# A change to a kernel

A Trainium2 kernel in raw Bass. Each change is traced through the code before it is run; then its result is given, and at the end why.

## The inputs

From the reference program:

~~~python
D_MODEL = 1024
BATCH = 1
SEQ = 1024
DEPTH = 2
N_MIXERS = 2
N_A_LAYERS = (DEPTH + 1) // 2
N_B_LAYERS = DEPTH // 2
A_HEADS = 16
A_HEAD_DIM = 64
A_WIDTH = A_HEADS * A_HEAD_DIM
DILATION_PAIRS = ((128, 1), (512, 4), (2048, 16))
N_DIL = len(DILATION_PAIRS)
A_QBLOCK = 128
A_IN_COLS = N_DIL * 3 * A_WIDTH + A_WIDTH
SSM_INNER = 2 * D_MODEL
SSM_HEAD_DIM = 64
SSM_HEADS = SSM_INNER // SSM_HEAD_DIM
SSM_STATE = 128
SSM_GROUPS = 4
SSM_CONV = 5
SSM_CHUNK = 128
SSM_CONV_DIM = SSM_INNER + 2 * SSM_GROUPS * SSM_STATE
SSM_IN_COLS = SSM_INNER + SSM_CONV_DIM + 2 * SSM_HEADS
DEEPNORM_ALPHA = (2 * DEPTH) ** 0.25
DEEPNORM_BETA = (8 * DEPTH) ** -0.25
LN_EPS = 1e-5
RMS_EPS = 1e-5
kernel_name = "hybrid_dilated_attn_ssd_encoder"
_drawn_inputs = setup_inputs
def setup_inputs(seed: int = 0) -> dict:
    key = jax.random.key(seed)
    ks = jax.random.split(key, 20)
    f32 = jnp.float32
    nrm = lambda k, shape, scale: jax.random.normal(k, shape, f32) * scale
    x = jax.random.normal(ks[0], (BATCH, SEQ, D_MODEL), f32)
    c = jax.random.normal(ks[1], (BATCH, D_MODEL), f32)
    ada_w = nrm(ks[2], (DEPTH, D_MODEL, 3 * D_MODEL), D_MODEL ** -0.5)
    ada_b = nrm(ks[3], (DEPTH, 3 * D_MODEL), 0.02)
    ln_g = 1.0 + nrm(ks[4], (DEPTH, D_MODEL), 0.02)
    ln_b = nrm(ks[5], (DEPTH, D_MODEL), 0.02)
    a_w_in = nrm(ks[6], (N_A_LAYERS, D_MODEL, A_IN_COLS), D_MODEL ** -0.5)
    a_w_out = nrm(ks[7], (N_A_LAYERS, A_WIDTH, D_MODEL), DEEPNORM_BETA * A_WIDTH ** -0.5)
    b_w_in = nrm(ks[8], (N_B_LAYERS, D_MODEL, SSM_IN_COLS), D_MODEL ** -0.5)
    b_conv_w = nrm(ks[9], (N_B_LAYERS, SSM_CONV, SSM_CONV_DIM), SSM_CONV ** -0.5)
    b_conv_b = nrm(ks[10], (N_B_LAYERS, SSM_CONV_DIM), 0.02)
    dt0 = jnp.exp(jax.random.uniform(ks[11], (N_B_LAYERS, 2, SSM_HEADS), f32,
                                     math.log(1e-3), math.log(1e-1)))
    b_dt_bias = dt0 + jnp.log(-jnp.expm1(-dt0))
    b_a_log = jnp.log(jax.random.uniform(ks[12], (N_B_LAYERS, 2, SSM_HEADS), f32, 1.0, 16.0))
    b_d = 1.0 + nrm(ks[13], (N_B_LAYERS, SSM_HEADS), 0.02)
    b_norm_w = 1.0 + nrm(ks[14], (N_B_LAYERS, SSM_INNER), 0.02)
    b_w_out = nrm(ks[15], (N_B_LAYERS, SSM_INNER, D_MODEL), DEEPNORM_BETA * SSM_INNER ** -0.5)
    return {"x": x, "c": c, "ada_w": ada_w, "ada_b": ada_b, "ln_g": ln_g, "ln_b": ln_b,
            "a_w_in": a_w_in, "a_w_out": a_w_out,
            "b_w_in": b_w_in, "b_conv_w": b_conv_w, "b_conv_b": b_conv_b,
            "b_dt_bias": b_dt_bias, "b_a_log": b_a_log, "b_d": b_d,
            "b_norm_w": b_norm_w, "b_w_out": b_w_out}
def setup_inputs(seed=0):
    import zlib
    import numpy as np
    out = dict(_drawn_inputs(seed))
    spreads = {}
    factors = {'ada_b': 4.64, 'b_conv_b': 8.0, 'b_d': 8.0, 'b_norm_w': 8.0}
    for name, (base, spread) in spreads.items():
        noise = np.random.default_rng([zlib.crc32(name.encode()), seed]).standard_normal(out[name].shape)
        drawn = base * np.exp(spread * noise) if base else spread * noise
        out[name] = __import__('jax').numpy.asarray(drawn.astype(out[name].dtype))
    for name, factor in factors.items():
        out[name] = (out[name] * factor).astype(out[name].dtype)
    return out
~~~

## The kernel

This version passes the check below. Parts that the changes do not touch are left out, as marked.

~~~python
from contextlib import ExitStack
import concourse.bass as bass
from concourse import mybir
F32 = mybir.dt.float32
F32R = mybir.dt.float32r
ALU = mybir.AluOpType
ACT = mybir.ActivationFunctionType
P = 128
SEQ = 1024
D = 1024
KT = D // P
HALF = 512
# ... lines 13 to 55 left out
    for first, last in ((True, False), (False, False), (False, True)):
# ... lines 57 to 72 left out
class Chain:
    def __init__(self, eng, sem, base):
        self.eng, self.sem, self.base, self.n = eng, sem, base, 0
    def link(self, ins):
        self.n += 1
        ins.then_inc(self.sem, 1)
        self.eng.wait_ge(self.sem, self.base + self.n)
def bcast(ap, n):
    return ap.unsqueeze(len(ap.shape)).broadcast_to(list(ap.shape) + [n])
def attention_phase(nc, io, keep):
    with ExitStack() as ctx:
# ... lines 84 to 197 left out
        def programs(block, after):
            @block.sync
            def _(sp):
# ... lines 201 to 329 left out
                for dst, src in ((gate_r, io["gate_row"][0]), (lng_r, io["ln_g"][0]), (lnb_r, io["ln_b"][0])):
                    sp.dma_start(dst, src.partition_broadcast(P)).then_inc(rows_in, 16)
# ... lines 332 to 345 left out
            def _(pool):
                def split_lo(n, slot):
                    pool.wait_ge(hi_done, n + 1)
                    nc.gpsimd.tensor_tensor(w_lo[:, slot].rearrange("p k c -> p (k c)"),
                                            w_raw[:, slot].rearrange("p k c -> p (k c)"),
                                            w_hi[:, slot].rearrange("p k c -> p (k c)").bitcast(F32),
                                            ALU.subtract).then_inc(lo_done, 1)
# ... lines 353 to 358 left out
                def merge(j):
                    pool.wait_ge(num_used, 3 * j + 6)
                    nc.gpsimd.tensor_tensor(wide[:, 0, :], wide[:, 0, :], wide[:, 1, :],
                                            ALU.add).then_inc(g_step, 1)
                    pool.wait_ge(g_step, 2 * j + 1)
                    nc.gpsimd.tensor_tensor(wide[:, 0, :], wide[:, 0, :], wide[:, 2, :],
                                            ALU.add).then_inc(g_step, 1)
# ... lines 366 to 387 left out
                for k in range(KT):
                    n = W_OUT0 + k
                    pool.wait_ge(hi_done, n + 1)
                    nc.gpsimd.tensor_tensor(wo_lo[:, k, :], w_raw[:, n % 2].rearrange("p k c -> p (k c)"),
                                            wo_hi[:, k, :].bitcast(F32), ALU.subtract).then_inc(lo_done, 1)
                pool.wait_ge(rows_in, 48)
                for m in range(MT - 1):
# ... lines 395 to 397 left out
                    nc.gpsimd.tensor_tensor(x1[:, m], x1[:, m], lnb_r, ALU.add).then_inc(out_ready, 1)
# ... lines 399 to 622 left out
            def _(act):
                def split_hi(n, slot, rounds):
                    act.wait_ge(w_in[slot], rounds * 16)
                    if not (isinstance(n, int) and n < 2):
                        act.wait_ge(pp_full, 2 * (n - 2) + 2)
                    nc.scalar.activation(w_hi[:, slot].rearrange("p k c -> p (k c)"),
                                         w_raw[:, slot].rearrange("p k c -> p (k c)"),
                                         ACT.Copy).then_inc(hi_done, 1)
# ... lines 631 to 698 left out
                def shares(j):
                    act.wait_ge(cd_ready, j + 1)
                    flat = cz[:, 0].rearrange("p g i -> p (g i)")
                    nc.scalar.activation(flat, flat, ACT.Exp, scale=-1.0).then_inc(ce_ready, 1)
# ... lines 703 to 706 left out
                nc.scalar.activation(cc[:, 1, :], cc[:, 0, :], ACT.Exp, scale=-1.0).then_inc(c_exp, 1)
# ... lines 708 to 836 left out
            def _(dve):
# ... lines 838 to 869 left out
                def silu(j, unit, half):
                    dve.wait_ge(pp_free, 20 * j + 12 + unit + 3)
                    dst = gate[:].rearrange("p (r i) -> p r i", r=16)[:, :, 32 * half:32 * half + 32]
                    nc.vector.scalar_tensor_tensor(dst, th[:].rearrange("p (r i) -> p r i", r=16), 1.0,
                                                   dst, ALU.add, ALU.mult).then_inc(gate_done, 1)
                def shares(ch, j):
# ... lines 876 to 879 left out
                    nc.vector.tensor_tensor(cz[:, 0], cz[:, 0], over, ALU.subtract).then_inc(cd_ready, 1)
# ... lines 881 to 892 left out
                def weigh_rows(k, acc, src, used):
                    if k == 0:
                        ins = nc.vector.tensor_scalar(acc, src, cond[:, k:k + 1], None, ALU.mult)
                    else:
                        dve.wait_ge(used, k)
                        ins = nc.vector.scalar_tensor_tensor(acc, src, cond[:, k:k + 1], acc, ALU.mult, ALU.add)
# ... lines 899 to 914 left out
                for k in range(KT):
                    if k % 2 == 0:
# ... lines 917 to 919 left out
                        nc.vector.tensor_scalar(h_ring[k % 4], trunk[:, k * D:(k + 1) * D],
                                                mods[:, 0, KT + k:KT + k + 1], mods[:, 0, k:k + 1],
                                                ALU.mult, ALU.add).then_inc(h_made[0], 1)
                    dve.wait_ge(h_made[k % 2], k // 2 + 1)
                    dve.wait_ge(h_hi, k + 1)
                    nc.vector.tensor_tensor(keep["h_lo0"][:, k, :], h_ring[k % 4],
                                            keep["h_hi0"][:, k, :].bitcast(F32), ALU.subtract).then_inc(h_lo, 1)
# ... lines 927 to 984 left out
                def y_rest(m):
                    dve.wait_ge(y_hi_done, m + 1)
                    src = x1[:, m, 0:(PAIRS - 1) * P].rearrange("p (k t) -> p k t", k=PAIRS - 1)
                    nc.vector.tensor_tensor(y_lo[:, m % 2, 0:PAIRS - 1, :], src,
                                            y_hi[:, m % 2, 0:PAIRS - 1, :].bitcast(F32),
                                            ALU.subtract).then_inc(y_lo_done, 1)
# ... lines 991 to 998 left out
                def merge_last(half):
# ... lines 1000 to 1007 left out
                    lc.link(last)
                    for g in (1, 2):
                        lc.link(nc.vector.tensor_tensor(by_g[0][:, 0], by_g[0][:, 0], by_g[0][:, g], ALU.add))
# ... lines 1011 to 1014 left out
                def last_rest(half):
                    dve.wait_ge(last_hi, half + 1)
                    cols = slice(half * HALF, (half + 1) * HALF)
                    nc.vector.tensor_tensor(y_last[:, 1, cols].rearrange("p (m t) -> p m t", m=4),
                                            x1[:, 4 * half:4 * half + 4, (PAIRS - 1) * P:PAIRS * P],
                                            y_last[:, 0, cols].bitcast(F32).rearrange("p (m t) -> p m t", m=4),
                                            ALU.subtract).then_inc(last_lo, 1)
                def normalise(m):
# ... lines 1023 to 1025 left out
                    for n in range(2):
                        ins = nc.vector.tensor_tensor(t[:, n * HALF:(n + 1) * HALF], acc[m % 4][:, n, :],
# ... lines 1028 to 1031 left out
                    nc.vector.scalar_tensor_tensor(t, x_arr[b][:], ALPHA, t, ALU.mult,
                                                   ALU.add).then_inc(t_added, 1)
                    dve.wait_ge(t_added, m + 1)
                    nc.vector.bn_stats(ln_stats[:, 0, :], t[:, 0:HALF])
                    lc.link(nc.vector.bn_stats(ln_stats[:, 1, :], t[:, HALF:D]))
                    lc.link(nc.vector.bn_aggr(ln_mv[:], ln_stats[:].rearrange("p a b -> p (a b)")))
                    if m >= 2:
                        dve.wait_ge(normed, m - 1)
                    nc.vector.tensor_scalar(sd[:, 0:1], ln_mv[:, 1:2], LN_EPS, None,
                                            ALU.add).then_inc(var_ready, 1)
                    dve.wait_ge(root_done, m + 1)
                    lc.link(nc.vector.reciprocal(sd[:, 2:3], sd[:, 1:2]))
# ... lines 1044 to 1046 left out
                    else:
                        nc.vector.tensor_scalar(t, t, ln_mv[:, 0:1], sd[:, 2:3], ALU.subtract,
# ... lines 1049 to 1066 left out
                lc.link(nc.vector.tensor_tensor(t, t, lng_r, ALU.mult))
                dve.wait_ge(out_ready, MT - 1)
                nc.vector.tensor_tensor(t, t, lnb_r, ALU.add).then_inc(out_ready, 1)
# ... lines 1070 to 1082 left out
SH = SSM_INNER // HD
NS = 128
GROUPS = 4
GH = SH // GROUPS
TAPS = 5
CH = SEQ // P
# ... lines 1089 to 1104 left out
def state_space_phase(nc, io, keep, first):
    with ExitStack() as ctx:
# ... lines 1107 to 1112 left out
        GW = GH * HD
        W2 = 2 * SH
# ... lines 1115 to 1136 left out
        xd = sb("xd", [P, 2, 2, GW])
        xw = sb("xw", [P, GW])
        hf = sb("hf", [P, 2, GW])
        with nc.sbuf_tensor("wd2", [P, 2, GW], F32R) as wd2:
            pass
        hb = sb("hb", [P, 2, GW])
        tri = sb("tri", [P, 3, P])
        fac = sb("fac", [P, 8 * CH * GH])
# ... lines 1145 to 1150 left out
        yo_p = ps("yo_p", [P, 2, GW])
        pp = ps("pp_s", [P, 2, HALF])
        fill = ps("fill", [P, HALF])
        bt_bank = ps("bt_p", [P, HALF])
        st_p = ps("st_p", [P, GW])
        yd_p = ps("yd_p", [P, GW])
# ... lines 1157 to 1168 left out
        o_raw = [w_raw[:].rearrange("p k c -> p (k c)"), bt[:].rearrange("p k c -> p (k c)"),
                 hf[:].rearrange("p a c -> p (a c)")]
        gate_r, lng_r, lnb_r = o_raw[0], o_raw[1], th[:].rearrange("p a c -> p (a c)")
        sq = hb[:].rearrange("p a c -> p (a c)").rearrange("p (k c) -> p k c", k=KT)
        sqs = xw[:].rearrange("p (a c) -> p a c", a=4)
        x_arr = [ew[:, b].rearrange("p d w -> p (d w)") for b in range(2)]
        x_new = [us[:].rearrange("p a c -> p (a c)"), hf[:].rearrange("p a c -> p (a c)")]
# ... lines 1176 to 1182 left out
        def acc(m, half):
            return (pp[:, half, :], yo_p[:, half, :], (st_p, fill)[half][:])[m % 3]
        def ps_q(m):
            return (bt_bank, yd_p)[m % 2][:, 0:1]
        CG = CH * GH
        def by_dir(k):
            return fac[:, k * CG:(k + 2) * CG].rearrange("p (c d h) -> p c d h", c=CH, d=2)
        f_shift, f_bias = (fac[:, k * CG:(k + 1) * CG].rearrange("p (c h) -> p c h", c=CH) for k in (0, 1))
        f_dt, f_in, f_tot = by_dir(2), by_dir(4), by_dir(6)
        def by_chunk(ap):
            return ap.rearrange("p (c w) -> p c w", c=CH)
        flat_rw = rw[:].rearrange("p a d h t -> p (a d h t)")
        fac_all = flat_rw[:, 0:GROUPS * 8 * CG].rearrange("p (g k) -> p g k", g=GROUPS)
# ... lines 1196 to 1206 stand in the diff
            return (pp[:, 0, :], pp[:, 1, :], bt_bank[:], st_p[:])[u] if u < 4 else pp[:, u % 2, :]
# ... lines 1208 to 1214 stand in the diff
                 "cb_full cbm_done gconv_done dg_set v_step").split()
        S, START = {}, {}
        for i, n in enumerate(names):
            S[n], START[n] = first["spent"][i] if i < len(first["spent"]) else (sem(n), 2)
        CONSTS = 16 * 7
        const_in, w_in = sem("const_in"), sem("w_in")
# ... lines 1221 to 1226 left out
        dt_full, neg_abs, exped, logged = sem("dt_full"), sem("neg_abs"), sem("exped"), sem("logged")
        a_done, ac_ready, cum_full, cum_ready = (sem("a_done"), sem("ac_ready"), sem("cum_full"),
                                                 sem("cum_ready"))
        row_full, row_done, row_out = sem("row_full"), sem("row_done"), sem("row_out")
        sums_done, in_exped, fac_made, fac_out = (sem("sums_done"), sem("in_exped"), sem("fac_made"),
                                                  sem("fac_out"))
# ... lines 1233 to 1267 left out
        def xw_of(n, k):
            return xd[:, 1, 0, :] if paired(n, k) and k % 2 else xw[:]
        def st_of(n, k):
            return yd_p[:] if paired(n, k) and k % 2 else st_p[:]
        def adds(c):
            return min(max(2 * c - 1, 0), NU)
        def begin(pool):
            for n in names[len(first["spent"]):]:
                pool.sem_inc(S[n], START[n])
        def load_w(sp, n):
            wait(sp, "lo_done", n)
            sp.dma_start(flat(w_raw[:]), io["b_w"][n]).then_inc(w_in, 16)
# ... lines 1280 to 1286 stand in the diff
        def split_lo(pool, n, slot):
            wait(pool, "hi_done", n + 1)
            nc.gpsimd.tensor_tensor(flat(w_lo[:, slot]), flat(w_raw[:]), flat(w_hi[:, slot]).bitcast(F32),
                                    ALU.subtract).then_inc(S["lo_done"], 1)
        def split_hi(act, n, slot):
            act.wait_ge(w_in, 16 * n + 16)
            if not isinstance(n, int) or n > 3:
                wait(act, "pp_full", 2 * n - 2)
            elif n > 1:
                wait(act, "pp_full", n + 1)
            nc.scalar.activation(flat(w_hi[:, slot]), flat(w_raw[:]), ACT.Copy).then_inc(S["hi_done"], 1)
# ... lines 1298 to 1321 left out
        def rest_h(dve, k, half):
            dve.wait_ge(h_hi, KT * half + k + 1)
            nc.vector.tensor_tensor(of_h("h_lo1", k, half), raw[:, k, :], of_h("h_hi1", k, half).bitcast(F32),
                                    ALU.subtract).then_inc(h_lo, 1)
# ... lines 1326 to 1328 left out
        def rest_dt(dve):
            dve.wait_ge(wd_hi_done, 1)
            nc.vector.tensor_tensor(wd_lo, wd, wd_hi.bitcast(F32), ALU.subtract).then_inc(wd_lo_done, 1)
        after = {"begin": begin, "load": load_w, "load_constants": load_constants, "split_lo": split_lo,
                 "split_hi": split_hi, "transpose_x": transpose_x, "modulate": modulate, "round": round_h,
                 "rest": rest_h, "round_dt": round_dt, "rest_dt": rest_dt}
        def programs(block):
            @block.sync
            def _(sp):
                def load_rows(j, c):
                    src = io["cum_rows"][c, :, bass.ds(j, 1)].rearrange("d a h t -> d (a h t)")
                    sp.dma_start(rw[:, c % 2].rearrange("p d h t -> p d (h t)"),
                                 src.partition_broadcast(P)).then_inc(rows_in[c % 2], 16)
                def load_ew(j, c):
                    for half in range(2):
                        src = io["exp_rows"][half, c, :, bass.ds(j, 1)].rearrange("d a k t -> d (a k t)")
                        sp.dma_start(ew[HD * half:HD * half + HD, c % 2],
                                     src.partition_broadcast(HD)).then_inc(ew_in[c % 2], 16)
                def load_fac(n):
                    sp.dma_start(fac[:], io["fac"][bass.ds(n, 1)].rearrange("a p k -> p (a k)")
                                 ).then_inc(fac_in, 16)
                def keep_hb(n, k):
                    wait(sp, "h_ready", NU * n + (k + 1))
# ... lines 1352 to 1359 stand in the diff
                sp.wait_ge(row_done, 4)
                for half in range(2):
# ... lines 1362 to 1374 stand in the diff
                def send(j, i):
                    kt, hf_ = i // 2, i % 2
                    wait(sp, "y_gated", 8 * j + (i + 1))
                    dst = io["yT"][4 * hf_:4 * hf_ + 4, :, bass.ds(4 * j + kt, 1), :]
                    sp.dma_start(dst.rearrange("m p a t -> p m (a t)"),
                                 y[:, kt, HALF * hf_:HALF * hf_ + HALF].rearrange("p (m t) -> p m t", m=4)
# ... lines 1381 to 1413 left out
                def group(j, last):
                    loads = {0: 2, 2: 3} if last else {0: 2, 1: 3, 3: 4, 4: 5, 5: 6, 7: 7}
                    sp.wait_ge(hb_out[0], 48 * j + 48)
                    for c in range(CH):
                        if c in loads:
                            load_w(sp, 10 * j + (XB + loads[c]))
# ... lines 1420 to 1424 left out
                        if c + 2 < CH - 1:
                            if c == 1:
                                sp.wait_ge(hb_out[1], 32 * j + 32)
                            sp.dma_start(hb[:, c % 2, :], io["hb"][c + 2]).then_inc(hb_in[c % 2], 16)
# ... lines 1429 to 1436 left out
                    for i in range(8):
                        if i % 2 == 0:
                            load_w(sp, 10 * j + (XB + 8 + i // 2))
# ... lines 1440 to 1466 left out
                for dst, src in ((gate_r, io["gate_row"]), (lng_r, io["ln_g"]), (lnb_r, io["ln_b"])):
                    sp.dma_start(dst, src[1].partition_broadcast(P)).then_inc(rows_set, 16)
# ... lines 1469 to 1479 left out
            def _(pool):
                def silu(f):
# ... lines 1482 to 1485 left out
                    nc.gpsimd.tensor_tensor(stage[:, f, :], stage[:, f, :], t, ALU.add
                                            ).then_inc(S["silu_done"], 2)
                def inputs(j, c):
                    wait(pool, "yd_full", CH * j + (c - 1))
                    nc.gpsimd.tensor_tensor(per_head(xd[:, c % 2, 0, :]), per_head(x[:, c, :]),
# ... lines 1491 to 1496 left out
                def weights_back(j, c):
# ... lines 1498 to 1500 left out
                    nc.gpsimd.tensor_tensor(rw[:, c % 2, 0], rw[:, c % 2, 1],
                                            cbm[:, c, 1, :].unsqueeze(1).broadcast_to([P, GH, P]),
                                            ALU.mult).then_inc(S["wb_done"], 1)
                def add_states(j, c):
                    wait(pool, "v_done", CH * j + (c + 1))
                    for d in (0, 1):
# ... lines 1507 to 1509 left out
                        nc.gpsimd.tensor_tensor(y_cols(c), y_cols(c),
                                                us[:, d, :].rearrange("p (k t) -> p k t", k=4),
                                                ALU.add).then_inc(S["y_added"], 1)
# ... lines 1513 to 1558 left out
                def sum_squares(n):
# ... lines 1560 to 1562 left out
                    for i, half in enumerate((4, 2)):
                        nc.gpsimd.tensor_tensor(sq[:, 0:half], sq[:, 0:half], sq[:, half:2 * half],
                                                ALU.add).then_inc(sq_step, 1)
                        pool.wait_ge(sq_step, 2 * n + i + 1)
                    if c == 0:
                        if m >= 4:
                            pool.wait_ge(tile_full, m - 3)
                        nc.gpsimd.tensor_tensor(slot, sq[:, 0:1], sq[:, 1:2], ALU.add).then_inc(sq_sum, 1)
                        return
                    nc.gpsimd.tensor_tensor(sq[:, 0:1], sq[:, 0:1], sq[:, 1:2], ALU.add).then_inc(sq_sum, 1)
                    pool.wait_ge(sq_sum, n + 1)
                    nc.gpsimd.tensor_tensor(slot, slot, sq[:, 0:1], ALU.add).then_inc(sq_whole, 1)
                def affine(m):
# ... lines 1576 to 1579 left out
                    nc.gpsimd.tensor_tensor(t, t, lnb_r, ALU.add).then_inc(out_ready, 1)
# ... lines 1581 to 1589 left out
            def _(pe):
# ... lines 1591 to 1596 left out
                def project(par, tile, slot, half, part):
                    if part == 0:
                        wait(pe, "lo_done", tile + 1)
                    for k in (2 * part, 2 * part + 1):
# ... lines 1601 to 1607 left out
                def outputs(j, c):
# ... lines 1609 to 1614 left out
                    for d, hs in ((0, hf), (1, hb)):
                        if (c, d) in ((0, 0), (CH - 1, 1)):
                            continue
                        for kt in range(4):
                            last = nc.tensor.matmul(yo_p[:, d, kt * P:(kt + 1) * P],
# ... lines 1620 to 1626 left out
                    for kt in range(4):
                        for d in range(2):
                            for half in range(2):
                                h = 2 * kt + half
                                last = nc.tensor.matmul(yd_p[HD * half:HD * half + HD, kt * P:(kt + 1) * P],
                                                        xd[:, c % 2, d, h * HD:(h + 1) * HD],
# ... lines 1633 to 1635 left out
                def unstage(n, i):
# ... lines 1637 to 1640 left out
                    for kt in range(4):
                        nc.tensor.transpose(fill[:, kt * P:(kt + 1) * P], stage[:, kt, c0:c0 + P], ident[:])
                    nc.tensor.transpose(bt_p, stage[:, 4, c0:c0 + P], ident[:]).then_inc(S["xu_full"], 1)
                def products(n, b):
# ... lines 1645 to 1647 left out
                    for c in range(4 * b, 4 * b + 4):
                        s, t = (stage[:, f, c * P:(c + 1) * P] for f in (4, 5))
                        last = nc.tensor.matmul(yo_p[:, b, c % 4 * P:(c % 4 + 1) * P], s, t,
                                                start=True, stop=True)
                    last.then_inc(S["cb_full"], 1)
                def project_dt(k, half):
                    for n, (w, h) in enumerate(((wd_hi, "h_hi1"), (wd_hi, "h_lo1"), (wd_lo, "h_hi1"))):
                        last = nc.tensor.matmul((fill, yd_p)[half][0:W2, :], w[:, k, :], of_h(h, k, half),
# ... lines 1656 to 1670 left out
                for k in range(KT):
                    pe.wait_ge(h_lo, KT + k + 1)
                    project_dt(k, 1)
                    project_k(bank(2), 0, 1, k)
                for k in range(KT):
                    project_k(bank(3), 1, 1, k)
# ... lines 1677 to 1697 stand in the diff
                                                           cum[:, c, :], ident[:])
                            last.then_inc(row_full, 1)
                        if u == UB - 1 and part in (1, 2):
                            unstage(0, part - 1)
                pe.wait_ge(sums_done, 1)
                for i in range(2, 8):
# ... lines 1704 to 1709 left out
                def group(j, last):
# ... lines 1711 to 1745 left out
                    for i in range(8):
# ... lines 1747 to 1751 left out
                        for part in range(2):
                            project(i % 2, 10 * j + (XB + f), f % 2, i % 2, part)
                        unstage(j + 1, i)
                        for part in range(2, 4):
                            project(i % 2, 10 * j + (XB + f), f % 2, i % 2, part)
# ... lines 1757 to 1797 left out
            def _(act):
# ... lines 1799 to 1812 left out
                def tanh(tile, f):
                    wait(act, "pp_free", 3 if isinstance(tile, int) and tile == 0 else 2 * tile + 2)
                    wait(act, "silu_done", 2 * tile)
                    for h in range(2):
                        nc.scalar.activation(th[:, h, :], stage[:, f, h * HALF:(h + 1) * HALF],
                                             ACT.Tanh).then_inc(S["tanh_done"], 1)
                def inputs(j, c):
# ... lines 1820 to 1822 left out
                    for h in range(GH):
                        cols = slice(h * HD, (h + 1) * HD)
                        last = put(xd[:, c % 2, 1, cols], x[:, c, cols], scale=f_dt[:, c, 1, h:h + 1])
# ... lines 1826 to 1840 left out
                def unstaged(n, i):
# ... lines 1842 to 1845 left out
                    put(x[:, 7 - i, :], fill[:])
# ... lines 1847 to 1853 left out
                def exponentials(j, c):
                    wait(act, "min_done", CH * j + (c + 1))
                    for h in range(GH):
                        last = nc.scalar.activation(rw[:, c % 2, 1, h, :], rw[:, c % 2, 1, h, :], ACT.Exp,
                                                    bias=f_bias[:, c, h:h + 1])
                    last.then_inc(S["exp_done"], 1)
                def first_centre(u):
                    f, h = UNIT_AT[u]
                    centre(u, u, f, h, bank(u))
# ... lines 1863 to 1866 left out
                for u in range(2):
                    first_centre(u)
                for k in range(KT):
                    modulate(act, k, 1)
                    round_h(act, k, 1)
                act.wait_ge(raw_full, 2)
                put(dt_raw[:, 0:HALF], fill[0:W2, :])
# ... lines 1874 to 1880 stand in the diff
                first_centre(3)
                split_hi(act, 3, 1)
                act.wait_ge(logged, 1)
                nc.scalar.activation(lg, r, ACT.Ln).then_inc(exped, 1)
                first_centre(4)
                tanh(1, 1)
# ... lines 1887 to 1897 stand in the diff
                    out = fac_all[:, :, 6 * CG:8 * CG].rearrange(
                        "p g (c d h) -> p d c g h", c=CH, d=2)[:, d]
                    last = nc.scalar.activation(
# ... lines 1901 to 1912 stand in the diff
                split_hi(act, 6, 0)
                act.wait_ge(first["out_sent"], 16 * MT)
                skip_weights(0)
                for i in range(8):
                    if i == 1:
                        first_centre(11)
                    if i == 4:
                        tanh(5, 5)
# ... lines 1921 to 1928 left out
                def group(j, last):
# ... lines 1930 to 1936 left out
                    def split(f):
                        split_hi(act, 10 * j + (XB + f), f % 2)
# ... lines 1939 to 1960 left out
                    for c in range(CH):
# ... lines 1962 to 1972 left out
                        if c in SILU:
                            tanh(tile(SILU[c]), SILU[c])
# ... lines 1975 to 1978 left out
                    for i in range(8):
# ... lines 1980 to 1984 left out
                        if i == 0:
                            tanh(tile(5), 5)
# ... lines 1987 to 2064 left out
            def _(dve):
# ... lines 2066 to 2069 left out
                def weights(j, c):
                    wait(dve, "wb_done", CH * j + (c + 1))
                    nc.vector.tensor_tensor(rw[:, c % 2, 1], rw[:, c % 2, 1],
                                            cbm[:, c, 0, :].unsqueeze(1).broadcast_to([P, GH, P]),
                                            ALU.mult).then_inc(S["wf_done"], 1)
                def update(n, k):
                    c = 7 - k if k < 7 else k - 7
                    wait(dve, "st_full", NU * n + (k + 1))
                    dst, came = hb[:, k % 2, :] if k < 7 else hf[:, (c + 1) % 2, :], st_of(n, k)
# ... lines 2079 to 2084 left out
                    d, src = (1, hb[:, (k - 1) % 2, :]) if k < 7 else (0, hf[:, c % 2, :])
                    for h in range(GH):
                        cols = slice(h * HD, (h + 1) * HD)
                        last = nc.vector.scalar_tensor_tensor(dst[:, cols], src[:, cols], f_tot[:, c, d, h:h + 1],
                                                              came[:, cols], ALU.mult, ALU.add)
                    last.then_inc(S["h_ready"], 1)
                def assemble(j, c):
# ... lines 2092 to 2095 left out
                    nc.vector.tensor_tensor(us[:, d0:d1], yo_p[:, d0:d1], ew[:, c % 2, d0:d1],
# ... lines 2097 to 2100 left out
                    nc.vector.tensor_tensor(y_cols(c), y_cols(c), yd_p[:].rearrange("p (k t) -> p k t", k=4),
                                            ALU.add).then_inc(S["v_done"], 1)
                def mask_products(n, b):
# ... lines 2104 to 2106 left out
                    src = yo_p[:, b, :].rearrange("p (c t) -> p c t", c=4)
                    nc.vector.tensor_tensor(cbm[:, 4 * b:4 * b + 4],
                                            src.unsqueeze(2).broadcast_to([P, 4, 2, P]),
                                            tri[:, 0:2, :].unsqueeze(1).broadcast_to([P, 4, 2, P]),
                                            ALU.mult).then_inc(S["cbm_done"], 1)
                def convolve(ch, xu, f, half, src=None, beside=None):
# ... lines 2113 to 2117 left out
                    if half:
                        edge = stage[:, f, HALF:HALF + 2]
                        ch.link(nc.vector.scalar_tensor_tensor(edge, src[:, 0:2], w[:, 2:3], edge, ALU.mult,
                                                               ALU.add))
                    for k in (0, 1, 3, 4):
                        a, b = max(half * HALF + 2 - k, 0), min(half * HALF + HALF + 2 - k, SEQ)
                        out = stage[:, f, a:b]
                        ins = nc.vector.scalar_tensor_tensor(
                            out, src[:, a - 2 + k - half * HALF:b - 2 + k - half * HALF], w[:, k:k + 1], out,
                            ALU.mult, ALU.add)
                        if k < TAPS - 1:
                            ch.link(ins)
# ... lines 2130 to 2133 left out
                def silu(tile, f):
                    for h in range(2):
                        wait(dve, "tanh_done", 2 * tile + (h + 1))
                        part = stage[:, f, h * HALF:(h + 1) * HALF]
                        nc.vector.scalar_tensor_tensor(part, th[:, h, :], 1.0, part, ALU.add,
                                                       ALU.mult).then_inc(S["silu_done"], 1)
                dc = Chain(dve, d_step, 0)
# ... lines 2141 to 2171 stand in the diff
                    one = [fac_all[:, :, k * CG:(k + 1) * CG].rearrange("p g (c h) -> p c g h", c=CH)
# ... lines 2173 to 2179 stand in the diff
                    last.then_inc(fac_made, 1)
                    dve.wait_ge(in_exped, 1)
                    for d in range(2):
                        last = nc.vector.tensor_tensor(two[1][d], by_group(dt, d), by_group(dif, d), ALU.mult)
                    last.then_inc(fac_made, 1)
                wait(dve, "gconv_done", 1)
                ch0 = Chain(dve, S["v_step"], START["v_step"])
                def first_unit(u, beside=None):
                    f, h = UNIT_AT[u]
                    convolve(ch0, u, f, h, bank(u), beside)
# ... lines 2190 to 2192 left out
                first_unit(0)
                next_rest()
                next_rest()
                first_unit(1, next_rest)
                next_rest()
                next_rest()
                first_unit(2)
                decays_a()
                first_unit(3)
                decays_b()
# ... lines 2203 to 2216 stand in the diff
                first_unit(11)
                update(0, 1)
                update(0, 2)
                silu(5, 5)
                update(0, 3)
                mask_products(0, 0)
# ... lines 2223 to 2230 left out
                def group(j, last):
# ... lines 2232 to 2234 left out
                    def silu_z(u):
                        wait(dve, "z_tanh", 8 * j + (u + 1))
                        nc.vector.scalar_tensor_tensor(z_of(u), th[:, u % 2, :], 1.0, pp[:, u % 2, :],
                                                       ALU.add, ALU.mult).then_inc(S["z_done"], 1)
# ... lines 2239 to 2280 left out
                    for i in range(8):
# ... lines 2282 to 2285 left out
                        ch.link(nc.vector.scalar_tensor_tensor(yv, th[:, i % 2, :], 1.0, yv, ALU.add, ALU.mult))
# ... lines 2287 to 2294 left out
                def o_rest(k):
# ... lines 2296 to 2298 left out
                    nc.vector.scalar_tensor_tensor(wo_lo(k), o_raw[k % 3], nw[:, k:k + 1], wo_hi(k).bitcast(F32),
                                                   ALU.mult, ALU.subtract).then_inc(o_lo_done, 1)
                def y_rest(n):
                    dve.wait_ge(y_hi_done, n + 1)
                    nc.vector.tensor_tensor(y_lo[n % 4], y_raw[n % 2], y_hi[n % 4].bitcast(F32),
                                            ALU.subtract).then_inc(y_lo_done, 1)
                lc = Chain(dve, l_step, 0)
                def normalise(m):
                    b = m % 2
                    dve.wait_ge(tile_full, m + 1)
                    lc.link(nc.vector.tensor_scalar(rms[:, 0:1], ps_q(m), 1.0 / (2 * D), RMS_EPS, ALU.mult,
                                                    ALU.add))
                    dve.sem_inc(ms_ready, 1)
                    dve.wait_ge(rms_root, m + 1)
                    lc.link(nc.vector.reciprocal(rms[:, 2:3], rms[:, 1:2]))
# ... lines 2314 to 2316 left out
                    for n in range(2):
                        ins = nc.vector.scalar_tensor_tensor(t[:, n * HALF:(n + 1) * HALF], acc(m, n),
# ... lines 2319 to 2323 left out
                    nc.vector.scalar_tensor_tensor(t, x_arr[b], ALPHA, t, ALU.mult, ALU.add).then_inc(t_added, 1)
                    dve.wait_ge(t_added, m + 1)
                    nc.vector.bn_stats(ln_stats[:, 0, :], t[:, 0:HALF])
                    lc.link(nc.vector.bn_stats(ln_stats[:, 1, :], t[:, HALF:D]))
                    lc.link(nc.vector.bn_aggr(ln_mv[:], ln_stats[:].rearrange("p a b -> p (a b)")))
                    nc.vector.tensor_scalar(ln_sd[:, 0:1], ln_mv[:, 1:2], LN_EPS, None,
                                            ALU.add).then_inc(var_ready, 1)
                    dve.wait_ge(root_done, m + 1)
                    lc.link(nc.vector.reciprocal(ln_sd[:, 2:3], ln_sd[:, 1:2]))
                    nc.vector.tensor_scalar(t, t, ln_mv[:, 0:1], ln_sd[:, 2:3], ALU.subtract,
# ... lines 2334 to 2354 left out
                lc.link(nc.vector.tensor_tensor(t, t, lng_r, ALU.mult))
                dve.wait_ge(out_ready, MT - 1)
                nc.vector.tensor_tensor(t, t, lnb_r, ALU.add).then_inc(out_ready, 1)
        return after, programs
def build(nc, io, out):
# ... lines 2360 to 2367 left out
    io["fac"] = scratch("fac_s", (GROUPS, P, 8 * CH * GH))
    io["hb"] = scratch("hb_s", (7, P, GH * HD))
# ... lines 2370 to 2393 left out
def kernel(**inputs):
# ... lines 2395 to 2398 left out
    arrays, io = {}, {}
# ... lines 2400 to 2402 left out
        io[name] = nc.dram_tensor(f"in_{name}", a.shape, F32, kind="ExternalInput").ap()
# ... lines 2404 to 2424 left out
    given("a_log", g["b_a_log"].reshape(1, 2 * SH))
# ... lines 2426 to 2445 left out
~~~

## The check

Each version is built for the chip and then run in the instruction-level simulator with its race detector on. The run must end, and the outputs must be finite and agree with the reference within bounds. A version can fail by a data race, a semaphore race, a deadlock, NaN or inf, wrong values, a read of memory that it has not written, or a refusal by the build. The simulator fills memory that was never written with NaN and refuses most reads of bytes that still belong to an earlier tile.

## Change 1, to the kernel above

~~~diff
--- before.py
+++ after.py
@@ -1196,11 +1196,10 @@
         row_cum = flat_rw[0:W2, 2 * SEQ:3 * SEQ]
         row_exp = flat_rw[0:W2, 3 * SEQ:4 * SEQ]
         raw = flat_rw.rearrange("p (k t) -> p k t", k=KT)
-        v, e, r, m = (by_chunk(b) for b in (xd[:, 0, 0, :], xd[:, 0, 1, :], hf[:, 0, :], hf[:, 1, :]))
-        lg, ac = by_chunk(hb[:, 0, :]), by_chunk(hb[:, 1, :])
+        e, m, ac = by_chunk(xd[:, 0, 1, :]), by_chunk(hf[:, 1, :]), by_chunk(hb[:, 1, :])
         cum, tot = by_chunk(us[:, 0, :]), by_chunk(us[:, 1, :])
         dif, dt = by_chunk(ew[:, 0, 0, :]), by_chunk(ew[:, 0, 1, :])
-        brow, arow = xw[:, 0:W2], xw[:, W2:2 * W2]
+        brow, a_raw = xw[:, 0:W2], xw[:, W2:2 * W2]
         wd, wd_hi, wd_lo = by_chunk(hf[:, 0, :]), by_chunk(wd2[:, 0, :]), by_chunk(wd2[:, 1, :])
         UNIT_AT = [(0, 0), (1, 0), (0, 1), (1, 1)] + [(f, h) for f in range(2, XB) for h in range(2)]
         def bank(u):
@@ -1208,7 +1207,8 @@
         def x_bank(n):
             return (yo_p, pp)[n // 2 % 2][:, n % 2, :] if n < KT else yo_p[:, n % 2, :]
         dt_raw = flat_rw[0:W2, 0:SEQ]
-        cum_p, tot_p, dt_p = fill, yd_p, yd_p
+        cum_p, tot_p, dt_p = by_chunk(fill[:]), by_chunk(yd_p[:]), by_chunk(yd_p[:])
+        arow, r, lg = yo_p[:, 0, 0:W2], by_chunk(yo_p[:, 1, :]), by_chunk(fill[:])
         names = ("hi_done lo_done pp_full pp_free centre_done tanh_done silu_done "
                  "add_done min_done exp_done wb_done wf_done xf_ready xb_ready xw_ready st_full h_ready "
                  "yo_full yd_full u_done v_done y_added y_set y_gated z_tanh z_done xu_full xu_free "
@@ -1280,7 +1280,7 @@
         def load_constants(sp):
             for dst, src in ((wd, io["w_dt"]), (tri[:], io["tri"]),
                              (brow, io["dt_bias"][0].partition_broadcast(P)),
-                             (arow, io["a_log"][0].partition_broadcast(P)),
+                             (a_raw, io["a_log"][0].partition_broadcast(P)),
                              (dskip[:], io["d_skip"][0].partition_broadcast(P)),
                              (conv[:], io["conv"]), (nw[:], io["norm_w"])):
                 sp.dma_start(dst, src).then_inc(const_in, 16)
@@ -1352,8 +1352,6 @@
                     sp.dma_start(io["hb"][6 - k], hb[:, k % 2, :]).then_inc(hb_out[k % 2], 16)
                 for n in range(2, 6):
                     load_w(sp, n)
-                sp.wait_ge(fac_made, 3)
-                sp.dma_start(io["fac"].rearrange("g p k -> p g k"), fac_all).then_inc(fac_out, 16)
                 sp.wait_ge(row_done, 2)
                 sp.dma_start(io["cum_rows"].rearrange("c d g h t -> (d g h) c t"),
                              row_cum.rearrange("r (c t) -> r c t", c=CH)).then_inc(row_out, 16)
@@ -1362,13 +1360,15 @@
                     sp.dma_start(io["exp_rows"][half].rearrange("c d g k t -> (d g k) c t"),
                                  row_exp[half:W2 - 1 + half:2, :].rearrange("r (c t) -> r c t", c=CH)
                                  ).then_inc(row_out, 16)
+                sp.wait_ge(fac_made, 3)
+                sp.dma_start(io["fac"].rearrange("g p k -> p g k"), fac_all).then_inc(fac_out, 16)
                 sp.wait_ge(fac_out, 16)
                 sp.dma_start(fac[:], io["fac"][0]).then_inc(fac_in, 16)
-                load_w(sp, 6)
                 sp.wait_ge(row_out, 16 * 3)
                 for c in range(2):
                     load_rows(0, c)
                     load_ew(0, c)
+                load_w(sp, 6)
                 load_w(sp, 7)
                 for k in range(5):
                     keep_hb(0, k)
@@ -1677,21 +1677,21 @@
                     if k == 3:
                         pe.wait_ge(raw_done, 1)
                         for c in range(CH):
-                            last = nc.tensor.transpose(dt_p[:, c * W2:(c + 1) * W2],
+                            last = nc.tensor.transpose(dt_p[:, c, :],
                                                        dt_raw[:, c * P:(c + 1) * P], ident[0:W2, 0:W2])
                         last.then_inc(dt_full, 1)
                 for u in range(4, UB):
                     wait(pe, "pp_free", u - 3 if u < 6 else u - 1)
                     for part in range(4):
                         project(u % 2, u // 2, u // 2 % 2, u % 2, part)
-                        if (u, part) == (8, 2):
+                        if (u, part) == (6, 1):
                             pe.wait_ge(ac_ready, 1)
-                            both = cum_p[:].rearrange("p (c d h) -> p d c h", c=CH, d=2)
+                            both = cum_p.rearrange("p c (d h) -> p d c h", d=2)
                             nc.tensor.matmul(both[:, 0], tri[:, 0, :], ac[:, :, 0:SH], start=True, stop=True)
                             nc.tensor.matmul(both[:, 1], tri[:, 1, :], ac[:, :, SH:W2], start=True, stop=True)
-                            nc.tensor.matmul(tot_p[:], tri[:, 2, :], hb[:, 1, :], start=True,
+                            nc.tensor.matmul(yd_p[:], tri[:, 2, :], hb[:, 1, :], start=True,
                                              stop=True).then_inc(cum_full, 1)
-                        if (u, part) == (9, 1):
+                        if (u, part) == (7, 0):
                             pe.wait_ge(cum_ready, 1)
                             for c in range(CH):
                                 last = nc.tensor.transpose(yo_p[0:W2, c // 4, c % 4 * P:(c % 4 + 1) * P],
@@ -1874,7 +1874,7 @@
                 put(dt_raw[:, HALF:SEQ], yd_p[0:W2, :]).then_inc(raw_done, 1)
                 first_centre(2)
                 split_hi(act, 2, 0)
-                nc.scalar.activation(arow, arow, ACT.Exp).then_inc(a_done, 1)
+                nc.scalar.activation(arow, a_raw, ACT.Exp).then_inc(a_done, 1)
                 tanh(0, 0)
                 act.wait_ge(neg_abs, 1)
                 nc.scalar.activation(e, e, ACT.Exp).then_inc(exped, 1)
@@ -1887,11 +1887,6 @@
                 first_centre(5)
                 split_hi(act, 4, 0)
                 tanh(2, 2)
-                first_centre(6)
-                first_centre(7)
-                split_hi(act, 5, 1)
-                tanh(3, 3)
-                first_centre(8)
                 act.wait_ge(sums_done, 1)
                 nc.scalar.activation(dif, dif, ACT.Exp).then_inc(in_exped, 1)
                 for d in range(2):
@@ -1901,12 +1896,17 @@
                         out, tot[:, :, SH * d:SH * d + SH].rearrange("p c (g h) -> p c g h", g=GROUPS),
                         ACT.Exp)
                 last.then_inc(fac_made, 1)
+                first_centre(6)
                 act.wait_ge(row_full, 1)
                 for n in range(2):
                     put(row_cum[:, n * HALF:(n + 1) * HALF], yo_p[0:W2, n, :]).then_inc(row_done, 1)
                 for n in range(2):
                     nc.scalar.activation(row_exp[:, n * HALF:(n + 1) * HALF], yo_p[0:W2, n, :],
                                          ACT.Exp).then_inc(row_done, 1)
+                first_centre(7)
+                split_hi(act, 5, 1)
+                tanh(3, 3)
+                first_centre(8)
                 first_centre(9)
                 tanh(4, 4)
                 first_centre(10)
@@ -2141,31 +2141,27 @@
                 W = [P, CH, W2]
                 def decays_a():
                     dve.wait_ge(dt_full, 1)
-                    dc.link(nc.vector.tensor_tensor(v, by_chunk(dt_p[:]),
-                                                    brow.unsqueeze(1).broadcast_to(W), ALU.add))
-                    nc.vector.scalar_tensor_tensor(e, v, -1.0, v, ALU.mult, ALU.min).then_inc(neg_abs, 1)
+                    dc.link(nc.vector.tensor_tensor(dt_p, dt_p, brow.unsqueeze(1).broadcast_to(W), ALU.add))
+                    dc.link(nc.vector.tensor_scalar(e, dt_p, -1.0, None, ALU.mult))
+                    nc.vector.tensor_tensor(e, dt_p, e, ALU.min).then_inc(neg_abs, 1)
                 def decays_b():
                     dve.wait_ge(exped, 1)
                     nc.vector.tensor_scalar(r, e, 1.0, None, ALU.add).then_inc(logged, 1)
+                    dve.wait_ge(logged, 1)
+                    dc.link(nc.vector.scalar_tensor_tensor(m, r, -1.0, e, ALU.add, ALU.subtract))
                 def decays_c():
-                    dve.wait_ge(logged, 1)
                     dve.wait_ge(exped, 2)
-                    dc.link(nc.vector.tensor_scalar(r, r, -1.0, None, ALU.add))
-                    dc.link(nc.vector.scalar_tensor_tensor(m, r, 0.0, lg, ALU.is_equal, ALU.add))
-                    dc.link(nc.vector.scalar_tensor_tensor(r, r, 0.0, r, ALU.is_equal, ALU.add))
-                def decays_d():
-                    dc.link(nc.vector.tensor_tensor(m, m, e, ALU.mult))
-                    dc.link(nc.vector.tensor_tensor(m, m, r, ALU.mult))
-                    dc.link(nc.vector.scalar_tensor_tensor(dt, v, 0.0, m, ALU.max, ALU.add))
+                    dc.link(nc.vector.tensor_tensor(m, lg, m, ALU.subtract))
+                    dc.link(nc.vector.scalar_tensor_tensor(dt, dt_p, 0.0, m, ALU.max, ALU.add))
                     dve.wait_ge(a_done, 1)
                     nc.vector.scalar_tensor_tensor(ac, dt, -1.0, arow.unsqueeze(1).broadcast_to(W),
                                                    ALU.mult, ALU.mult).then_inc(ac_ready, 1)
                 def sums():
                     dve.wait_ge(cum_full, 1)
-                    nc.vector.tensor_copy(cum, by_chunk(cum_p[:])).then_inc(cum_ready, 1)
-                    dc.link(nc.vector.tensor_copy(tot, by_chunk(tot_p[:])))
+                    nc.vector.tensor_copy(cum, cum_p).then_inc(cum_ready, 1)
+                    nc.vector.tensor_copy(tot, tot_p)
                     dve.wait_ge(cum_ready, 1)
-                    nc.vector.tensor_tensor(dif, tot, cum, ALU.subtract).then_inc(sums_done, 1)
+                    nc.vector.tensor_tensor(dif, tot_p, cum, ALU.subtract).then_inc(sums_done, 1)
                 def by_group(ap, d):
                     return ap[:, :, SH * d:SH * d + SH].rearrange("p c (g h) -> p c g h", g=GROUPS)
                 def factors():
@@ -2173,7 +2169,7 @@
                            for k in (0, 1)]
                     two = [[fac_all[:, :, k * CG:(k + 2) * CG].rearrange(
                         "p g (c d h) -> p d c g h", c=CH, d=2)[:, d] for d in range(2)] for k in (2, 4)]
-                    nc.vector.tensor_tensor(one[0], by_group(cum, 1), by_group(cum, 0), ALU.subtract)
+                    nc.vector.tensor_tensor(one[0], by_group(cum_p, 1), by_group(cum, 0), ALU.subtract)
                     nc.vector.tensor_scalar(one[1], by_group(cum, 1), -1.0, None, ALU.mult)
                     for d in range(2):
                         last = nc.vector.tensor_copy(two[0][d], by_group(dt, d))
@@ -2203,14 +2199,11 @@
                 first_unit(4)
                 decays_c()
                 first_unit(5)
-                dc.link(nc.vector.reciprocal(r, r))
+                sums()
                 first_unit(6)
-                decays_d()
-                first_unit(7)
-                sums()
-                first_unit(8)
                 factors()
-                first_unit(9)
+                for u in range(7, 10):
+                    first_unit(u)
                 silu(4, 4)
                 first_unit(10)
                 update(0, 0)
~~~

### Trace

**Step 1. Hunks in order.**
- Aliases: `v` goes; `r`, `lg`, `arow` leave SBUF. `e`, `m`, `ac` keep their bytes; `a_raw` takes old `arow`'s `xw` columns.
- PSUM views: `cum_p` and `lg` are `fill`; `tot_p` and `dt_p` are `yd_p`; `arow` is `yo_p` bank 0, columns 0:64; `r` is `yo_p` bank 1.
- Constants: the `a_log` load lands in `a_raw`.
- SP: the `fac` store follows the row stores; `load_w(6)` follows `load_rows`/`load_ew`.
- PE: sums move from (8,2) to (6,1), row transposes from (9,1) to (7,0).
- ACT: Exp goes from `a_raw` to `arow`; factor exponentials and row copies move ahead of units 7 and 8.
- DVE: new log1p arithmetic; the reciprocal and `decays_d` go; `sums` follows unit 5, `factors` follows unit 6.

**Step 2. Shapes and operands.** SH = 32, W2 = 64, CH = 8, so a [P, 8, 64] view is 512 fp32, one bank. Are two PSUM inputs ever given to one VectorE instruction? The PSUM page says the second would read as zeros.
- Bias: `dt_p` and `brow` (`xw`): one.
- `e`: `dt_p` and `e`: one.
- `m` first: `r` and `e`; then `lg` and `m`: one each.
- `dt`: `dt_p` and `m`: one. `ac`: `dt` (`ew`) and `arow`: one.
- `dif`: `tot_p` and `cum` (`us`): one. `one[0]`: `cum_p` and `cum`: one.

PSUM outputs are all fp32 from VectorE or ScalarE. GpSimd and DMA get none of the moved names: the load goes to `a_raw`, which is why it was split from `arow`.

**Step 3. Arithmetic.** With r = fl(1+e), the new m is (r−1)−e and the result is ln(r)−m = ln(r)+e−(r−1). The exact first-order correction divides by r; with e at most 1, the omitted factor acts only on a rounding error near 6e-8. For e = 1e-8, r = 1, ln = 0, m = −1e-8, and the result is 1e-8. The removed `is_equal` guard protected a division that no longer exists. dt = max(dt_p, 0)+m is softplus as before.

**Step 4. `yo_p` before its new use.** Could `arow` or `r` overwrite a live x transpose? For n ≥ KT, `x_bank` is `yo_p[:, n % 2, :]`. ACT runs `modulate(act, k, 1)` for all k before `raw_full` 2 and before `nc.scalar.activation(arow, a_raw, ACT.Exp)`. DVE writes `r` only after `dt_full`, which needs `raw_done`, which ACT posts after those modulations. First-half consumers are left out, but the second-half transposes reuse the same banks ahead of this.

**Step 5. `yd_p` and `fill` lifetimes.** PE's eight transposes into `yd_p` wait for `raw_done`, posted on the copy out of `yd_p[0:W2]`. DVE adds the bias in place, linked, and last reads `dt_p` in the linked `dt`. `ac_ready` follows, and PE waits for it before writing totals there.

ACT writes `lg` over `fill` after its own copy of `fill[0:W2]`. DVE waits `exped` 2, reads `lg` linked, then posts `ac_ready`; only then do the cumulative matmuls write `fill`. Their two start matmuls cover disjoint columns and neither accumulates further.

**Step 6. Longer reads of `fill`.** `factors` now reads `cum_p` after `sums`. The next printed PE write of `fill` is `unstage(0, 0)` at u = 11, part 1. That unit waits `pp_free` u−1 = 10, so units 0 to 9 have been released. DVE runs `factors` between units 6 and 7. The increment itself stands in omitted convolve lines; `tanh` needing `pp_free` before reading `stage` fits a release by convolution, on DVE's FIFO behind `factors`.

`tot_p` is read twice. The second read posts `sums_done`, awaited by PE after the loop. The unlinked copy to `tot` precedes that instruction on DVE, and ACT reads `tot` only after `sums_done`. `dif` no longer reads `tot`, so dropping the link exposes no same-engine read.

**Step 7. Row transposes over `yo_p`.** At (7,0) PE waits `cum_ready`, which follows `cum_full` and `ac_ready`. DVE's reads of `r` and `arow` are before `ac_ready`; ACT's Ln read of `r` is before `exped` 2. Both banks are free.

**Step 8. Both readers of `r`.** DVE posts `logged`, waits `logged` 1 and reads `r` for `m`. ACT waits the same value and reads `r` for Ln. Nothing orders the two reads, and they can overlap in `yo_p` bank 1 across all quadrants. They never conflict as data: neither writes `r`. But the PSUM page reports that ScalarE-read against VectorE-read on one bank and quadrant raises `PSUM_COLLISION` on silicon. No printed wait closes this. It is a failure only if the simulator's detector counts read against read, which nothing printed settles. It stays open.

**Step 9. Progress.** PE at u = 6 needs `pp_free` 5, and DVE releases unit 4 before `decays_c`. `exped` 2 needs ACT past `first_centre(3)` and `split_hi(act, 3, 1)`, whose `pp_full` is 4. At (6,1) PE posts `cum_full`; DVE, after unit 5, runs `sums`. ACT has done `first_centre(5)`, `split_hi(4)` with `pp_full` 6, and `tanh(2,2)` with `pp_free` 6, all available. Then `sums_done` releases the exponentials and unit 6's centre.

PE at u = 7 needs `pp_free` 6 (unit 5) and `cum_ready`, then posts `row_full`; ACT's wait there needs nothing later from ACT. Unit 8 needs `pp_free` 7 (unit 6) and `lo_done` 5 from `split_hi(4)`. `split_hi(5)` needs `pp_full` 8, after `first_centre(7)`. `factors` needs `in_exped`, posted before unit 6's centre. No cycle appears.

**Step 10. SP order and SBUF reuse.** Loads 2 to 5 come first, then `row_done` 2 and 4, then `fac_made` 3 (two DVE, one ACT). None needs `load_w(6)`: the loop's last tile is 11//2 = 5. `load_rows` overwrites all of `rw` only after `fac_out` 16 and `row_out` 48. `load_ew` overwrites `dif` and `dt` after `fac_made` 3 has covered their readers. `fac_all` occupies flat columns 0:2048 and the rows begin at 2048, so swapping their order mixes no bytes. `dt_raw` at 0:1024 was consumed before `dt_full`. `update(0, 1)` writes `hb[:, 1]` after unit 11, long after PE read `ac`.

**Step 11. Weighing.** Values, lifetimes, operand limits and waits close on the printed lines. The riskiest new write is `arow`/`r` in `yo_p`, closed against PE by `pe.wait_ge(ac_ready, 1)` and `cum_ready`. The one open item is the simultaneous read of `r`; if the detector flags read pairs in one bank, a PSUM conflict comes first. Otherwise the version is expected to finish with correct values. A pass is the likelier forecast, with clear doubt.

Verdict before the run: it passes the check (chance of passing: 64 in 100).

### Result

The version failed with a data race.

~~~text
PsumBankConflict: PSUM bank conflict (core 0): Activation READ(yo_p) and the earlier DVE READ(yo_p) both use PSUM bank 1, partitions 0-31, and nothing orders them: the earlier instruction is DVE instruction #1271 and engine Activation is only synchronized with DVE instructions through #1270.
Prior Instruction I-9691 : DVE TensorScalarPtr wait:S[logged_s]>=1 out=[dt.float32@hf_set+512:[[1024, 128], [1, 512]]] in=[dt.float32@yo_p_set+512:[[1024, 128], [1, 512]], -1, dt.float32@xd_set+512:[[2048, 128], [1, 512]]] op0=AluOpType.add reverse0=False op1=AluOpType.subtract reverse1=False apply_transpose=False is_tensor_scalar_addr=False is_scalar_tensor_tensor=True is_tensor_tensor_scan=False negate_second_output=False  update:S[d_step_s]++1
Current Instruction I-8433 : ACT Activation wait:S[logged_s]>=1 out=[dt.float32@fill_set:[[512, 128], [1, 512]]] in=[dt.float32@yo_p_set+512:[[1024, 128], [1, 512]], 0, 1, 0] func=ActivationFunctionType.Ln  update:S[exped_s]++1
~~~

## Trying a fix

Step 8 found this fault. DVE #1271 (I-9691) is the link that computes `m`, ACT I-8433 is the Ln; both wait `logged` 1 and read `r` in `yo_p` bank 1. The repair places DVE's read behind `exped` 2, which Ln posts.

~~~diff
--- before.py
+++ after.py
@@ -2148,8 +2148,8 @@
                     dve.wait_ge(exped, 1)
                     nc.vector.tensor_scalar(r, e, 1.0, None, ALU.add).then_inc(logged, 1)
+                def decays_c():
                     dve.wait_ge(logged, 1)
+                    dve.wait_ge(exped, 2)
                     dc.link(nc.vector.scalar_tensor_tensor(m, r, -1.0, e, ALU.add, ALU.subtract))
-                def decays_c():
-                    dve.wait_ge(exped, 2)
                     dc.link(nc.vector.tensor_tensor(m, lg, m, ALU.subtract))
                     dc.link(nc.vector.scalar_tensor_tensor(dt, dt_p, 0.0, m, ALU.max, ALU.add))
~~~

`exped` 2 is posted when Ln completes, so DVE reads bank 1 only afterwards. The chain keeps its count, `r` and `e` keep their values, and the read still precedes `ac_ready`, behind which PE reuses `yo_p`. No new wait cycle arises, since DVE already waited `exped` 2 there. The other PSUM handovers printed are ordered; left-out users of `fill`, `yd_p` and `yo_p` are the remaining risk. Chance of passing: 87 in 100.

The patched version passed the check.

The run confirms that the race is gone, no second fault shows and the values stay within bounds; the patched version was not run on a chip. The patch cures the fault. It gives up the overlap of the `m` instruction with Ln; the kept `dve.wait_ge(logged, 1)` is already implied by `exped` 2. The other place to mend is ACT, where Ln could wait for the link that forms `m`.

## Why change 1 failed

The PSUM page of the Trainium skill decides the case: two engines may not access one bank and quadrant at once, reads against reads included. Before the change `r` was `hf[:, 0, :]` in SBUF, and DVE's next use of it stood behind `exped` 2. On a chip the page measured this pairing raising `PSUM_COLLISION` on 20 of 20 executes when the streams overlap; whether these two reads overlap there was not tested.

The trace in hindsight. Step 8 found the exact pair, then left it as "a failure only if the simulator's detector counts read against read, which nothing printed settles". Step 11 carried that into a forecast of a pass. It was assumed that two reads without a data conflict might be exempt.

The printed text weighed the other way. The check names data races without exempting read pairs, and the PSUM page reports a hardware error for this engine pair. An access pair that no printed wait orders and that a skill page calls an error should have been ranked as the finding, not as doubt.

Step 2 tested PSUM operands for legality within one instruction, not for concurrent access by two engines. The waits of step 9 and the offsets of step 10 agree with the code, and the patched version ran to the end on them.

To carry over. When a change moves a scratch tensor from SBUF to PSUM, list every pair of accesses by different engines to its bank and quadrant, reads against reads included, and find the wait that orders each pair. Two consumers on different engines released by the same semaphore value are unordered with each other unless another wait orders them.
